# A change to a kernel

A Trainium2 kernel in Tile. Each change is traced through the code before it is run; then its result is given, and at the end why.

## The inputs

From the reference program:

~~~python
D_MODEL = 1024
BATCH = 1
SEQ = 256
DEPTH = 1
N_MIXERS = 4
NORM_EPS = 1e-6
NEG_INF = -1e30
F32 = jnp.float32
MOBA_HEADS = 16
MOBA_HEAD_DIM = D_MODEL // MOBA_HEADS
MOBA_BLOCK = 256
MOBA_TOPK = 3
MOBA_Q_CHUNK = 16
RWKV_HEAD_DIM = 64
RWKV_HEADS = D_MODEL // RWKV_HEAD_DIM
RWKV_DECAY_LORA = 64
RWKV_AAA_LORA = 64
RWKV_GATE_LORA = 160
RWKV_GN_EPS = 64e-5
RWKV_N_MIX = 6
SSD_D_INNER = 2 * D_MODEL
SSD_HEAD_DIM = 64
SSD_HEADS = SSD_D_INNER // SSD_HEAD_DIM
SSD_GROUPS = 4
SSD_STATE = 128
SSD_CONV = 4
SSD_CHUNK = 128
SSD_CONV_DIM = SSD_D_INNER + 2 * SSD_GROUPS * SSD_STATE
SSD_IN_DIM = SSD_D_INNER + SSD_CONV_DIM + SSD_HEADS
SSD_NORM_EPS = 1e-5
CONF_KERNEL = 31
CONF_LN_EPS = 1e-5
D_FF = 2816
FFN_CONV = 3
kernel_name = 'hybrid_moba_rwkv7_ssd_conformer'
~~~

The reference program's inputs, by name, type and shape:

~~~text
x: float32 [1, 256, 1024]
norm_mix: float32 [1, 1024]
norm_ffn: float32 [1, 1024]
norm_final: float32 [1024]
ffn_w_up: float32 [1, 1024, 5632]
ffn_conv_w: float32 [1, 3, 5632]
ffn_conv_b: float32 [1, 5632]
ffn_w_down: float32 [1, 2816, 1024]
moba_w_qkv: float32 [1, 1024, 3072]
moba_w_o: float32 [1, 1024, 1024]
rwkv_mu: float32 [0, 6, 1024]
rwkv_w_rkv: float32 [0, 3, 1024, 1024]
rwkv_w0: float32 [0, 1024]
rwkv_w1: float32 [0, 1024, 64]
rwkv_w2: float32 [0, 64, 1024]
rwkv_a0: float32 [0, 1024]
rwkv_a1: float32 [0, 1024, 64]
rwkv_a2: float32 [0, 64, 1024]
rwkv_g1: float32 [0, 1024, 160]
rwkv_g2: float32 [0, 160, 1024]
rwkv_k_k: float32 [0, 1024]
rwkv_k_a: float32 [0, 1024]
rwkv_r_k: float32 [0, 16, 64]
rwkv_gn_w: float32 [0, 1024]
rwkv_gn_b: float32 [0, 1024]
rwkv_w_o: float32 [0, 1024, 1024]
ssd_w_in: float32 [0, 1024, 5152]
ssd_conv_w: float32 [0, 4, 3072]
ssd_conv_b: float32 [0, 3072]
ssd_dt_bias: float32 [0, 32]
ssd_a_log: float32 [0, 32]
ssd_d: float32 [0, 32]
ssd_norm_w: float32 [0, 2048]
ssd_w_out: float32 [0, 2048, 1024]
conf_w_pw1: float32 [0, 1024, 2048]
conf_b_pw1: float32 [0, 2048]
conf_dw_w: float32 [0, 31, 1024]
conf_dw_b: float32 [0, 1024]
conf_ln_w: float32 [0, 1024]
conf_ln_b: float32 [0, 1024]
conf_w_pw2: float32 [0, 1024, 1024]
conf_b_pw2: float32 [0, 1024]
~~~

## The kernel

This version passes the check below.

~~~python
from contextlib import ExitStack
import concourse.bass as bass
import concourse.tile as tile
from concourse import mybir
from concourse._compat import with_exitstack
F32 = mybir.dt.float32
F32R = mybir.dt.float32r
BF16 = mybir.dt.bfloat16
AF = mybir.ActivationFunctionType
ALU = mybir.AluOpType
AX = mybir.AxisListType
P = 128
S = 256
D = 1024
KT = D // P
NP = 8
DFF = 2816
NC = DFF // P
EPS = 1e-6
NPRM = 16 + 4 * 44
NEG = -1e30
BIG = 3e38
QSCALE = 0.125
START = [
    "QH1", "HV0", "HV1", "QL1", "LV0", "SS0", "V0", "LV1", "SS1", "QH0", "RS", "V1", "HQ0", "BC", "V2", "KF0", "KF1",
    "KH0", "QL0", "KL0", "HQ1", "LQ0", "V3", "LQ1", "VH1", "VH0", "VL1", "VL0"
]
LAST = [
    "KH-", "Ha0", "W0", "QL-", "OL-", "Hb1", "KL-", "La0", "SC", "MX", "Hw30", "Lb1", "Ha1", "E0", "E1", "La1",
    "RC", "N1", "TR6", "TH6", "TL6", "W2", "W1", "Hb0", "Lw30", "N0", "PV6", "Hw50", "TR7", "W3", "Lb0", "Hw40",
    "Lw40", "TH7", "TL7", "OH6", "Hw60", "Lw50", "OL6", "PV7", "OH7", "OL7", "Hc0", "Hw70", "Lw60", "Lc0", "W4",
    "Lw70"
]
SCHED = [
    ("OL", 1), ("KH", 1), ("QL", 1), ("H0", 0), ("KL", 1), ("L0", 0), ("A", 0), ("TR", 0), ("H1", 0),
    ("SC", 0), ("TH", 0), ("MX", 0), ("E0", 0), ("E1", 0), ("TL", 0), ("RC", 0), ("QH", 0), ("L1", 0),
    ("N0", 0), ("B", 0), ("KF", 0), ("N1", 0), ("H2", 0), ("PV", 0), ("OH", 0), ("L2", 0)
]
@with_exitstack
def hybrid_layer(ctx: ExitStack, tc: tile.TileContext, a):
    nc = tc.nc
    pe, dve, act, pool = nc.tensor, nc.vector, nc.scalar, nc.gpsimd
    cst = ctx.enter_context(tc.tile_pool(name="cst", bufs=1))
    wp = ctx.enter_context(tc.tile_pool(name="wp", bufs=1))
    wk = ctx.enter_context(tc.tile_pool(name="wk", bufs=2))
    ps = ctx.enter_context(tc.tile_pool(name="ps", bufs=1, space=bass.MemoryType.PSUM))
    ctx.enter_context(tc.manual_schedule())
    def f32(t):
        return t.bitcast(F32)
    def psA():
        return ps.tile([P, 512], F32, name="psA", tag="A", bufs=4)
    def psS(i):
        return ps.tile([P, 512], F32, name=f"psS{i}", tag=f"S{i}")
    def psT():
        return ps.tile([P, 2, 512], F32, name="psT", tag="T")
    ones = cst.tile([P, P], F32, name="ones")
    pool.memset(ones, 1.0)
    ident = cst.tile([P, P], F32, name="ident")
    pool.affine_select(out=ident, in_=ones, pattern=[[-1, P]], compare_op=ALU.is_equal,
                       fill=0.0, base=0, channel_multiplier=1)
    mask = cst.tile([P, S], F32, name="mask")
    pool.memset(mask, 0.0)
    pool.affine_select(out=mask[:, P:S], in_=mask[:, P:S], pattern=[[-1, P]], compare_op=ALU.is_ge,
                       fill=NEG, base=0, channel_multiplier=1)
    neghalf = cst.tile([P, 2], F32, name="neghalf")
    pool.memset(neghalf, -0.5)
    pads = [[cst.tile([P, S + 2], F32, name=f"pad{i}{g}") for g in range(2)] for i in range(2)]
    for i in range(2):
        for g in range(2):
            pool.memset(pads[i][g][:, 0:2], 0.0)
    KMh = [cst.tile([P, 2, S], F32R, name=f"KMh{i}") for i in range(2)]
    KMl = [cst.tile([P, 2, S], F32R, name=f"KMl{i}") for i in range(2)]
    for i in range(2):
        for t in (KMh[i], KMl[i]):
            pool.memset(f32(t[64:P, 0, :]), 0.0)
            pool.memset(f32(t[0:64, 1, :]), 0.0)
    x_sb = cst.tile([P, 2, D], F32, name="x_sb")
    head = cst.tile([P, NPRM + 3 * KT * S], F32, name="head")
    prm = head[:, :NPRM]
    first = head[:, NPRM:].rearrange("p (i k s) -> p i k s", i=3, k=KT)
    XTr = first[:, 0]
    x1 = XTr.rearrange("p (t k) s -> p t (k s)", t=2)
    XT = cst.tile([P, KT, 2, S], F32R, name="XT")
    XTh, XTl = XT[:, :, 0, :], XT[:, :, 1, :]
    R = cst.tile([P, S], F32, name="R")
    st = cst.tile([P, 32], F32, name="st")
    nc.sync.dma_start(head[:, NPRM - 16:NPRM + S], a["head"][:, NPRM - 16:])
    nc.scalar.dma_start(first[:, 1, 0, :], a["first"][:, 0, 1, :])
    nc.sync.dma_start(first[:, 2, 0, :], a["first"][:, 0, 2, :])
    for k in range(1, KT):
        if k < 3:
            nc.sync.dma_start(first[:, 0:2, k, :], a["first"][:, k, 0:2])
            nc.sync.dma_start(first[:, 2, k, :], a["first"][:, k, 2])
        else:
            nc.sync.dma_start(first[:, :, k, :], a["first"][:, k])
    act.activation(st[:, 31:32], neghalf[:, 0:1], AF.Exp)
    wps = psA()
    warm = nc.const_aps.tensor(1.0, [P, 512], BF16)
    for i in range(8):
        pe.matmul(wps, warm[:, :P], warm, start=True, stop=True)
    flat = head[:, NPRM:].rearrange("p (i c) -> p i c", i=3)
    raws = [flat[:, 1], flat[:, 2]] + [wp.tile([P, 2048], F32, name=f"raw{i}") for i in range(2)]
    free = [2, 3]
    def hi2():
        return wp.tile([P, 2048], F32R, name="whi", tag="whi", bufs=2)
    def lo2():
        return wp.tile([P, 2048], F32R, name="wlo", tag="wlo", bufs=2)
    def raw1():
        return wp.tile([P, 1024], F32, name="rawd", tag="rawd", bufs=3)
    def hi1():
        return wp.tile([P, 1024], F32R, name="dhi", tag="dhi", bufs=3)
    def lo1():
        return wp.tile([P, 1024], F32R, name="dlo", tag="dlo", bufs=3)
    live = {2048: 0, 1024: 0}
    cap = {2048: 4, 1024: 3}
    pumping = [None]
    class Unit:
        def __init__(self, src, size, pieces):
            self.src, self.size, self.n, self.left, self.hi = src, size, pieces, pieces, None
        def load(self, pieces=1):
            if self.size == 2048:
                self.slot = free.pop(0)
            self.raw = raws[self.slot] if self.size == 2048 else raw1()
            live[self.size] += 1
            w = self.size // pieces
            for i in range(pieces):
                nc.sync.dma_start(self.raw[:, i * w:(i + 1) * w], self.src[:, i * w:(i + 1) * w])
            return self
        def alloc(self, hi=None, lo=None):
            if hi is not None:
                self.hi, self.lo = hi, lo
                return
            self.hi = hi2() if self.size == 2048 else hi1()
            self.lo = lo2() if self.size == 2048 else lo1()
        def sl(self, i):
            w = self.size // self.n
            return slice(i * w, (i + 1) * w)
        def hi_cols(self, c):
            act.activation(self.hi[:, c], self.raw[:, c], AF.Copy)
        def lo_cols(self, c):
            dve.tensor_sub(self.lo[:, c], self.raw[:, c], f32(self.hi[:, c]))
        def split_hi(self, i):
            if self.hi is None:
                self.alloc()
            self.hi_cols(self.sl(i))
        def split_lo(self, i):
            self.lo_cols(self.sl(i))
            self.left -= 1
            if not self.left:
                self.done()
        def done(self):
            if self.size == 2048:
                free.append(self.slot)
            live[self.size] -= 1
            if pumping[0]:
                pumping[0]()
        def split(self, i):
            self.split_hi(i)
            self.split_lo(i)
        def v(self, t, k):
            return t.rearrange("p (k c) -> p k c", k=k)
    QK = [Unit(a["wqk"][j - 2] if j > 1 else None, 2048, 2) for j in range(NP)]
    VW = [Unit(a["wv"][i], 2048, 2) for i in range(4)]
    WO = [Unit(a["wo"][j], 1024, 1) for j in range(NP)]
    UP = [Unit(a["wup"][c], 2048, 2) for c in range(NC)]
    DN = [Unit(a["wdn"][c], 1024, 1) for c in range(NC)]
    for j in range(2):
        QK[j].slot = j
        live[2048] += 1
    VW[0].load(2)
    nc.sync.dma_start(head[:, :NPRM - 16], a["head"][:, :NPRM - 16])
    VW[1].load(2)
    for t in range(2):
        nc.sync.dma_start(x_sb[:, t, :], a["x"][t * P:(t + 1) * P, :])
    cw = prm[:, 0:132].rearrange("p (j c) -> p j c", j=3)
    cb = prm[:, 132:176]
    g1 = prm[:, 176:184]
    g2 = prm[:, 184:192]
    def mm3(out, l, r, first, last):
        (lh, ll), (rh, rl) = l, r
        pe.matmul(out, lh, rh, start=first, stop=False)
        pe.matmul(out, lh, rl, start=False, stop=False)
        pe.matmul(out, ll, rh, start=False, stop=last)
    def gain_hi(k, src, g):
        act.activation(XTh[:, k, :], src, AF.Copy, scale=g[:, k:k + 1])
    def gain_lo(k, src, g):
        dve.scalar_tensor_tensor(XTl[:, k, :], src, g[:, k:k + 1], f32(XTh[:, k, :]),
                                 op0=ALU.mult, op1=ALU.subtract)
    def proj(out, unit, k, off):
        h, l = unit.v(unit.hi, KT), unit.v(unit.lo, KT)
        mm3(out[:, :S], (h[:, k, off:off + P], l[:, k, off:off + P]), (XTh[:, k, :], XTl[:, k, :]),
            k == 0, k == KT - 1)
    def ssq(src, col, junk):
        act.activation(junk, src, AF.Square, accum_out=st[:, col:col + 1])
    def rstd(cin, cout, n=1):
        dve.tensor_scalar(st[:, cin:cin + n], st[:, cin:cin + n], 1.0 / D, EPS, op0=ALU.mult, op1=ALU.add)
        pool.tensor_tensor(st[:, cout:cout + n], st[:, cin:cin + n], neghalf[:, :n], op=ALU.pow)
    def bcast_R(c, alloc):
        rp = alloc()
        for t in range(2):
            pe.transpose(rp[:, t * P:(t + 1) * P], st[:, c + t:c + t + 1].to_broadcast([P, P]), ident)
        act.activation(R, rp[:, :S], AF.Copy)
    Vh = wp.tile([P, 2, D], F32R, name="Vh")
    Vl = wp.tile([P, 2, D], F32R, name="Vl")
    OTh = wp.tile([P, NP, S], F32R, name="OTh")
    OTl = wp.tile([P, NP, S], F32R, name="OTl")
    qps, kps, SP, PR, PT, OP = {}, {}, {}, {}, {}, {}
    KF, QH, QL = {}, {}, {}
    rows = [slice(0, 64), slice(64, P)]
    def q_hi(j):
        QH[j] = wk.tile([P, S], F32R, name="QH", tag="mh", bufs=3)
        act.activation(QH[j], qps[j][:, :S], AF.Copy)
    def q_lo(j):
        QL[j] = wk.tile([P, S], F32R, name="QL", tag="ml", bufs=3)
        dve.tensor_sub(QL[j], qps[j][:, :S], f32(QH[j]))
    def k_evac(j):
        KF[j] = wk.tile([P, S], F32, name="KF", tag="QT")
        dve.tensor_mul(KF[j], kps[j][:, :S], R)
    def k_hi(j):
        for h in range(2):
            act.activation(KMh[j % 2][rows[h], h, :], KF[j][rows[h], :], AF.Copy)
    def k_lo(j):
        for h in range(2):
            dve.tensor_sub(KMl[j % 2][rows[h], h, :], KF[j][rows[h], :], f32(KMh[j % 2][rows[h], h, :]))
    def scores(j):
        kh, kl = KMh[j % 2], KMl[j % 2]
        SP[j] = []
        for t in range(2):
            q, n = slice(t * P, (t + 1) * P), (t + 1) * P
            SP[j].append(psS(t)[:, :2 * n].rearrange("p (h s) -> p h s", h=2))
            mm3(SP[j][t], (QH[j][:, q], QL[j][:, q]), (kh[:, :, :n], kl[:, :, :n]), True, True)
    mx, sm = {}, {}
    def softmax_dve(j):
        PR[j] = wk.tile([P, 2, 384], F32, name="PR")
        mx[j] = wk.tile([P, 4], F32, name="mx")
        for t in range(2):
            c = slice(0, P) if t == 0 else slice(P, P + S)
            for h in range(2):
                dve.tensor_tensor_reduce(PR[j][:, h, c], SP[j][t][:, h, :], mask[:, P:S] if t == 0 else mask,
                                         st[:, 4 + t:5 + t], BIG, ALU.add, ALU.min,
                                         mx[j][:, 2 * t + h:2 * t + h + 1])
    def softmax_exp(j, t):
        if t == 0:
            sm[j] = wk.tile([P, 8], F32, name="sm")
        c = slice(0, P) if t == 0 else slice(P, P + S)
        for h in range(2):
            i = 2 * t + h
            act.activation(PR[j][:, h, c], PR[j][:, h, c], AF.Exp, scale=-1.0,
                           bias=mx[j][:, i:i + 1], accum_out=sm[j][:, i:i + 1])
    def softmax_recip(j):
        dve.reciprocal(sm[j][:, 4:8], sm[j][:, 0:4])
    def softmax_norm(j, t):
        for h in range(2):
            r = sm[j][:, 4 + 2 * t + h:5 + 2 * t + h]
            if t == 0:
                act.activation(PR[j][:, h, 0:P], PR[j][:, h, 0:P], AF.Copy, scale=r)
            else:
                dve.tensor_scalar(PR[j][:, h, P:P + S], PR[j][:, h, P:P + S], r, None, op0=ALU.mult)
    def transp(j):
        PT[j] = psT()
        for h in range(2):
            for b in range(3):
                pe.transpose(PT[j][:, h, b * P:(b + 1) * P], PR[j][:, h, b * P:(b + 1) * P], ident)
    pth, ptl = {}, {}
    def pt_hi(j):
        pth[j] = wk.tile([P, 2, 384], F32R, name="pth", bufs=1)
        ptl[j] = wk.tile([P, 2, 384], F32R, name="ptl", bufs=1)
        act.activation(pth[j], PT[j][:, :, 0:384], AF.Copy)
    def pt_lo(j):
        dve.tensor_sub(ptl[j], PT[j][:, :, 0:384], f32(pth[j]))
    def pv(j, alloc=None):
        OP[j] = (alloc or psA)()
        o = OP[j].rearrange("p (h q) -> p h q", h=2)
        OP[j] = o
        c = slice(j * P, (j + 1) * P)
        mm3(o, (Vh[:, 0, c], Vl[:, 0, c]), (pth[j][:, :, 0:S], ptl[j][:, :, 0:S]), True, False)
        mm3(o[:, :, P:S], (Vh[:, 1, c], Vl[:, 1, c]), (pth[j][:, :, S:384], ptl[j][:, :, S:384]), False, True)
    def o_hi(j):
        for h in range(2):
            r = slice(64 * h, 64 * h + 64)
            act.activation(OTh[r, j, :], OP[j][r, h, :], AF.Copy)
    def o_lo(j):
        for h in range(2):
            r = slice(64 * h, 64 * h + 64)
            dve.tensor_sub(OTl[r, j, :], OP[j][r, h, :], f32(OTh[r, j, :]))
    def v_mm(half, part, vp, ts=(0, 1), kks=range(4)):
        u = VW[2 * half + part]
        h, l = u.v(u.hi, 4), u.v(u.lo, 4)
        for t in ts:
            for kk in kks:
                k = 4 * part + kk
                tk = slice(t * P, (t + 1) * P)
                mm3(vp[t], (XTh[:, k, tk], XTl[:, k, tk]), (h[:, kk, :], l[:, kk, :]), k == 0, k == KT - 1)
    def v_hi(half, vp, t):
        c = slice(half * 512, (half + 1) * 512)
        act.activation(Vh[:, t, c], vp[t], AF.Copy, scale=st[:, 2 + t:3 + t])
    def v_lo(half, vp, t):
        c = slice(half * 512, (half + 1) * 512)
        dve.scalar_tensor_tensor(Vl[:, t, c], vp[t], st[:, 2 + t:3 + t], f32(Vh[:, t, c]),
                                 op0=ALU.mult, op1=ALU.subtract)
    def qproj(j):
        qps[j] = psA()
        for k in range(KT):
            proj(qps[j], QK[j], k, 0)
    def kproj(j):
        kps[j] = psA()
        for k in range(KT):
            proj(kps[j], QK[j], k, P)
    for j in range(2):
        qps[j], kps[j] = psA(), psA()
        QK[j].alloc()
    for k in range(KT):
        c = slice(S * k, S * k + S)
        if k == 0:
            dve.tensor_scalar(XTh[:, k, :], XTr[:, k, :], g1[:, k:k + 1], None, op0=ALU.mult)
        else:
            gain_hi(k, XTr[:, k, :], g1)
        for j in range(2):
            act.activation(QK[j].hi[:, c], first[:, 1 + j, k, :], AF.Copy)
        gain_lo(k, XTr[:, k, :], g1)
        for j in range(2):
            dve.tensor_sub(QK[j].lo[:, c], first[:, 1 + j, k, :], f32(QK[j].hi[:, c]))
        outs = [(o[j], QK[j], off) for j in range(2) for o, off in ((qps, 0), (kps, P))]
        for some in ((outs[:2], outs[2:]) if k < 3 else (outs,)):
            for o, u, off in some:
                pe.matmul(o[:, :S], u.v(u.hi, KT)[:, k, off:off + P], XTh[:, k, :], start=k == 0, stop=False)
            for o, u, off in some:
                pe.matmul(o[:, :S], u.v(u.hi, KT)[:, k, off:off + P], XTl[:, k, :], start=False, stop=False)
            for o, u, off in some:
                pe.matmul(o[:, :S], u.v(u.lo, KT)[:, k, off:off + P], XTh[:, k, :], start=False, stop=k == KT - 1)
    QK[0].done()
    QK[1].done()
    VW[0].alloc(OTh.rearrange("p j s -> p (j s)"), OTl.rearrange("p j s -> p (j s)"))
    for i in range(2):
        VW[0].split(i)
    t01 = psT()
    vp = [t01[:, 0, :], t01[:, 1, :]]
    def halves(u, key):
        return {f"{n}{key}{i}": (lambda f=f, i=i: f(i)) for n, f in (("H", u.split_hi), ("L", u.split_lo)) for i in range(u.n)}
    def scales():
        rstd(0, 2, 2)
        dve.tensor_scalar(st[:, 4:6], st[:, 2:4], -QSCALE, None, op0=ALU.mult)
    start = {"V0": lambda: v_mm(0, 0, vp), "V1": lambda: v_mm(0, 1, vp, (0,), (0, 1)), "V2": lambda: v_mm(0, 1, vp, (0,), (2, 3)),
             "V3": lambda: v_mm(0, 1, vp, (1,)), "KH0": lambda: k_hi(0), "KL0": lambda: k_lo(0),
             "RS": scales, "BC": lambda: bcast_R(2, lambda: psS(0)), **halves(VW[1], "V"), **halves(QK[2], "Q")}
    for i in range(2):
        start |= {f"QH{i}": lambda i=i: q_hi(i), f"QL{i}": lambda i=i: q_lo(i), f"KF{i}": lambda i=i: k_evac(i),
                  f"SS{i}": lambda i=i: ssq(x_sb[:, i, :], i, x1[:, i, :]),
                  f"VH{i}": lambda i=i: v_hi(0, vp, i), f"VL{i}": lambda i=i: v_lo(0, vp, i)}
    QK[2].load(2)
    for name in START:
        start[name]()
    order = [QK[3], QK[4], QK[5], VW[2], VW[3], QK[6], QK[7]] + WO[:3] + UP[:3] + WO[3:] + [UP[3], DN[0]]
    for c in range(4, NC):
        order += [UP[c], DN[c - 3]]
    order += DN[NC - 3:]
    def pump():
        while order and live[order[0].size] < cap[order[0].size]:
            order.pop(0).load()
    pumping[0] = pump
    pump()
    def steps(a_mm, b_mm, j, s_j, t_j, nxt):
        nxt = [(u, i) for u in nxt for i in range(u.n)]
        d = {"A": a_mm, "B": b_mm, "SC": lambda: scores(s_j), "MX": lambda: softmax_dve(s_j),
             "E0": lambda: softmax_exp(s_j, 0), "E1": lambda: softmax_exp(s_j, 1),
             "RC": lambda: softmax_recip(s_j), "N0": lambda: softmax_norm(s_j, 0), "N1": lambda: softmax_norm(s_j, 1),
             "KH": lambda: k_hi(s_j + 1), "KL": lambda: k_lo(s_j + 1)}
        for n, (u, i) in enumerate(nxt):
            d[f"H{n}"], d[f"L{n}"] = (lambda u=u, i=i: u.split_hi(i)), (lambda u=u, i=i: u.split_lo(i))
        if j is not None:
            d |= {"QH": lambda: q_hi(j), "QL": lambda: q_lo(j), "KF": lambda: k_evac(j)}
        if t_j is not None:
            d |= {"TR": lambda: transp(t_j), "TH": lambda: pt_hi(t_j), "TL": lambda: pt_lo(t_j), "PV": lambda: pv(t_j),
                  "OH": lambda: o_hi(t_j), "OL": lambda: o_lo(t_j)}
        return d
    ticks = [{}]
    def tick(*args):
        ticks.append(steps(*args))
        for name, lag in SCHED:
            ticks[-1 - lag].get(name, lambda: None)()
    def qk_tick(j, *args):
        tick(lambda: qproj(j), lambda: kproj(j), j, *args)
    qk_tick(2, 0, None, [QK[3]])
    qk_tick(3, 1, 0, [QK[4]])
    qk_tick(4, 2, 1, [QK[5]])
    qk_tick(5, 3, 2, [VW[2]])
    vp = [psA(), psA()]
    def v1_b():
        v_mm(1, 1, vp)
        for t in range(2):
            v_hi(1, vp, t)
            v_lo(1, vp, t)
    for i in range(2):
        VW[3].split(i)
    tick(lambda: v_mm(1, 0, vp), v1_b, None, 4, 3, [QK[6]])
    qk_tick(6, 5, 4, [QK[7], WO[0]])
    qk_tick(7, 6, 5, [WO[1], WO[2]])
    acc = {}
    for h in range(2):
        for t in range(2):
            acc[t, h] = psA()
    def wo_mm(j, t, half):
        ts = slice(t * P, (t + 1) * P)
        hs = slice(half * 512, (half + 1) * 512)
        mm3(acc[t, half], (OTh[:, j, ts], OTl[:, j, ts]), (WO[j].hi[:, hs], WO[j].lo[:, hs]), j == 0, j == NP - 1)
    def wo_all(j):
        for half in range(2):
            for t in range(2):
                wo_mm(j, t, half)
    def flat2(t):
        return t.rearrange("p a b -> p (a b)")
    def up_alloc(c):
        if c % 4 == 2:
            UP[c].alloc(flat2(Vh), flat2(Vl))
        elif c % 4 == 3:
            UP[c].alloc(flat2(OTh), flat2(OTl))
    def up2():
        up_alloc(2)
        UP[2].split_hi(0)
    last = {f"{k}-": f for k, f in ticks[-1].items()}
    for u, key in [(UP[0], "a"), (UP[1], "b")] + [(WO[i], f"w{i}") for i in range(3, NP)]:
        last |= halves(u, key)
    for i in range(5):
        last[f"W{i}"] = lambda i=i: wo_all(i)
    last |= {"SC": lambda: scores(7), "MX": lambda: softmax_dve(7), "E0": lambda: softmax_exp(7, 0),
             "E1": lambda: softmax_exp(7, 1), "RC": lambda: softmax_recip(7), "N0": lambda: softmax_norm(7, 0),
             "N1": lambda: softmax_norm(7, 1), "Hc0": up2, "Lc0": lambda: UP[2].split_lo(0)}
    for i in (6, 7):
        last |= {f"TR{i}": lambda i=i: transp(i), f"TH{i}": lambda i=i: pt_hi(i), f"TL{i}": lambda i=i: pt_lo(i),
                 f"PV{i}": lambda i=i: pv(i, lambda: psS(i - 6)), f"OH{i}": lambda i=i: o_hi(i), f"OL{i}": lambda i=i: o_lo(i)}
    for name in LAST:
        last[name]()
    gps = {}
    t01 = psT()
    xt = [[t01[:, 0, :], t01[:, 1, :]], [psS(0), psS(1)]]
    def residual(t, half):
        hs = slice(half * 512, (half + 1) * 512)
        dve.tensor_add(x1[:, t, hs], acc[t, half], x_sb[:, t, hs])
    def xtr(half, t):
        v = [b.rearrange("p (k s) -> p k s", k=2) for b in xt[half]]
        for k in range(4):
            pe.transpose(v[k // 2][:, k % 2, t * P:(t + 1) * P], x1[:, t, (4 * half + k) * P:(4 * half + k + 1) * P], ident)
    def xsplit(half, ks):
        v = [b.rearrange("p (k s) -> p k s", k=2) for b in xt[half]]
        for k in ks:
            gain_hi(4 * half + k, v[k // 2][:, k % 2, :], g2)
        for k in ks:
            gain_lo(4 * half + k, v[k // 2][:, k % 2, :], g2)
    def wide(c):
        return 3 <= c < NC - 1
    def up(c, g, ks):
        if (c, g) not in gps:
            gps[c, g] = psA()
        for k in ks:
            if not wide(c):
                proj(gps[c, g], UP[c], k, g * P)
                continue
            h, l = (UP[c].v(t, KT)[:, k, g * P:(g + 1) * P] for t in (UP[c].hi, UP[c].lo))
            pe.matmul(gps[c, g], h, XT[:, k], start=k == 0, stop=False)
            pe.matmul(gps[c, g][:, :S], l, XTh[:, k, :], start=False, stop=k == KT - 1)
    for t in range(2):
        wo_mm(5, t, 0)
        wo_mm(6, t, 0)
    for t in range(2):
        wo_mm(7, t, 0)
        residual(t, 0)
    wo_mm(5, 0, 1)
    xtr(0, 0)
    wo_mm(6, 0, 1)
    xtr(0, 1)
    wo_mm(7, 0, 1)
    xsplit(0, (0, 1))
    residual(0, 1)
    xsplit(0, (2, 3))
    UP[2].split_hi(1)
    ssq(x1[:, 0, :], 8, x_sb[:, 0, :])
    for j in (5, 6, 7):
        wo_mm(j, 1, 1)
    residual(1, 1)
    UP[2].split_lo(1)
    xtr(1, 0)
    up(0, 0, range(4))
    xtr(1, 1)
    up(0, 1, range(4))
    up(1, 0, range(4))
    xsplit(1, (0, 1))
    xsplit(1, (2, 3))
    ssq(x1[:, 1, :], 9, x_sb[:, 1, :])
    rstd(8, 10, 2)
    for k in range(4, KT):
        up(0, 0, (k,))
        up(0, 1, (k,))
    bcast_R(10, lambda: psT()[:, 0, :])
    up(1, 0, range(4, KT))
    up(1, 1, range(KT))
    gF = [wk.tile([P, 512], F32, name=f"gF{i}", tag="PR") for i in range(2)]
    for i in range(2):
        nc.scalar.dma_start(gF[i], bass.AP(tensor=a["gF"].tensor, offset=a["gF"].offset + 512 * i, ap=[[0, P], [1, 512]]))
    def fold():
        for i in range(2):
            act.activation(gF[i], gF[i], AF.Copy, scale=32.0)
    y = {}
    mh, ml = {}, {}
    def scale_r(c, g):
        u, v = pads[c % 2][g][:, 2:S + 2], gps[c, g]
        if wide(c):
            act.activation(u, v[:, S:], AF.Copy)
            dve.tensor_add(u, v[:, :S], u)
            dve.tensor_mul(u, u, R)
        else:
            dve.tensor_mul(u, v[:, :S], R)
    def center(c, g):
        y[c, g] = wk.tile([P, S], F32, name=f"y{g}", tag=f"y{g}")
        act.activation(y[c, g], pads[c % 2][g][:, 2:S + 2], AF.Identity, scale=cw[:, 2, g * NC + c:g * NC + c + 1],
                       bias=cb[:, g * NC + c:g * NC + c + 1])
    def conv(c, g, j):
        col = g * NC + c
        dve.scalar_tensor_tensor(y[c, g], pads[c % 2][g][:, j:j + S], cw[:, j, col:col + 1], y[c, g],
                                 op0=ALU.mult, op1=ALU.add)
    def down(c, t, lo, hi):
        ts = slice(t * P, (t + 1) * P)
        mm3(da[t][lo // 512], (mh[c][:, ts], ml[c][:, ts]), (DN[c].hi[:, lo:hi], DN[c].lo[:, lo:hi]),
            c == 0, c == (NC - 4 if t and lo else NC - 1))
    def down_t(c, t):
        down(c, t, 0, 512)
        down(c, t, 512, D)
    def last_chain(c):
        sact = wk.tile([P, S], F32, name="sact", tag="QT")
        act.activation(sact, y[c, 0], AF.Silu)
        m = wk.tile([P, S], F32, name="m", tag="KT")
        y[c, 1] = wk.tile([P, S], F32, name="y1", tag="y1")
        mh[c] = wk.tile([P, S], F32R, name="mh", tag="mh", bufs=3)
        ml[c] = wk.tile([P, S], F32R, name="ml", tag="ml", bufs=3)
        pad, col = pads[c % 2][1], NC + c
        dve.tensor_mul(pad[:, 2:S + 2], gps[c, 1][:, :S], R)
        w, bias = cw[:, 2, col:col + 1], cb[:, col:col + 1]
        dve.tensor_scalar(y[c, 1][:, :P], pad[:, 2:2 + P], w, bias, op0=ALU.mult, op1=ALU.add)
        act.activation(y[c, 1][:, P:], pad[:, 2 + P:2 + S], AF.Identity, scale=w, bias=bias)
        for t in range(2):
            s, at = slice(t * P, (t + 1) * P), lambda j: slice(t * P + j, (t + 1) * P + j)
            for j in (1, 0):
                dve.scalar_tensor_tensor(y[c, 1][:, s], pad[:, at(j)], cw[:, j, col:col + 1], y[c, 1][:, s],
                                         op0=ALU.mult, op1=ALU.add)
            dve.tensor_mul(m[:, s], sact[:, s], y[c, 1][:, s])
            dve.tensor_copy(mh[c][:, s], m[:, s])
            dve.tensor_sub(ml[c][:, s], m[:, s], f32(mh[c][:, s]))
    for c in range(NC):
        lone, nu = c == NC - 1, UP[c + 3] if c + 3 < NC else None
        if c > 1:
            up(c, 0, range(KT))
        if c == 5:
            fold()
        if not lone:
            DN[c].split_hi(0)
        else:
            scale_r(c, 0)
            center(c, 0)
            DN[c].split_lo(0)
            conv(c, 0, 1)
            conv(c, 0, 0)
        if c > 1:
            up(c, 1, range(KT))
        if lone:
            last_chain(c)
            continue
        scale_r(c, 0)
        scale_r(c, 1)
        center(c, 0)
        center(c, 1)
        if nu:
            up_alloc(c + 3)
            nu.split_hi(0)
        if 0 < c < NC - 1:
            DN[c].split_lo(0)
        for j in (1, 0):
            conv(c, 0, j)
            conv(c, 1, j)
        sact = wk.tile([P, S], F32, name="sact", tag="QT")
        act.activation(sact, y[c, 0], AF.Silu)
        if nu:
            nu.split_hi(1)
            nu.split_lo(0)
        m = wk.tile([P, S], F32, name="m", tag="KT")
        dve.tensor_mul(m, sact, y[c, 1])
        mh[c] = wk.tile([P, S], F32R, name="mh", tag="mh", bufs=3)
        ml[c] = wk.tile([P, S], F32R, name="ml", tag="ml", bufs=3)
        act.activation(mh[c], m, AF.Copy)
        if nu:
            nu.split_lo(1)
        dve.tensor_sub(ml[c], m, f32(mh[c]))
        if c == 0:
            DN[c].split_lo(0)
        if c == NC - 2:
            DN[c + 1].alloc(hi2()[:, :D], lo2()[:, :D])
            DN[c + 1].split_hi(0)
        if c == 2:
            t01 = psT()
            da = [[t01[:, 0, :], t01[:, 1, :]], [psS(0), psS(1)]]
        if 2 <= c < NC - 1:
            for t in range(2):
                down_t(c - 2, t)
    c0, c1, c2 = NC - 3, NC - 2, NC - 1
    junk = XT.rearrange("p k i s -> p (k i s)")
    halves = [slice(0, 512), slice(512, D)]
    def last_add(t, hs, src):
        dve.tensor_add(x1[:, t, hs], src, x1[:, t, hs])
    def last_ssq(t, hs, col):
        act.activation(junk[:, hs], x1[:, t, hs], AF.Square, accum_out=st[:, col:col + 1])
    def gains(t, half, eng=dve):
        eng.tensor_mul(x_sb[:, t, halves[half]], x1[:, t, halves[half]], gF[half])
    def scaled(t, hs):
        act.activation(x_sb[:, t, hs], x_sb[:, t, hs], AF.Copy, scale=st[:, 14 + t:15 + t])
    def rsqrt(t, col):
        pool.tensor_tensor(st[:, 14 + t:15 + t], st[:, col:col + 1], neghalf[:, :1], op=ALU.pow)
    def out(eng, t, hs):
        eng.dma_start(a["out"][t * P:(t + 1) * P, hs], x_sb[:, t, hs])
    down_t(c0, 0)
    down_t(c1, 0)
    for h in range(2):
        pe.matmul(da[0][h], mh[c2][:, :P], DN[c2].hi[:, halves[h]], start=False, stop=False)
        pe.matmul(da[0][h], mh[c2][:, :P], DN[c2].lo[:, halves[h]], start=False, stop=False)
        pe.matmul(da[0][h], ml[c2][:, :P], DN[c2].hi[:, halves[h]], start=False, stop=True)
    for h in range(2):
        last_add(0, halves[h], da[0][h])
        last_ssq(0, halves[h], 16 + h)
        if h == 0:
            gains(0, 0, pool)
    q = [slice(512, 768), slice(768, D)]
    last_add(1, halves[1], da[1][1])
    own = [psA(), psA()]
    def down_own(i):
        for c in (c0, c1, c2):
            mm3(own[i][:, :256], (mh[c][:, P:], ml[c][:, P:]), (DN[c].hi[:, q[i]], DN[c].lo[:, q[i]]), c == c0, c == c2)
    dve.tensor_scalar(st[:, 20:21], st[:, 16:17], st[:, 17:18], D * EPS, op0=ALU.add, op1=ALU.add)
    rsqrt(0, 20)
    for c in (c0, c1, c2):
        down(c, 1, 0, 512)
    last_add(1, halves[0], da[1][0])
    last_ssq(1, halves[0], 18)
    down_own(0)
    last_add(1, q[0], own[0][:, :256])
    last_ssq(1, q[0], 19)
    gains(0, 1)
    down_own(1)
    last_add(1, q[1], own[1][:, :256])
    dve.tensor_scalar(st[:, 21:22], st[:, 18:19], st[:, 19:20], D * EPS, op0=ALU.add, op1=ALU.add)
    dve.tensor_tensor_reduce(R, x1[:, 1, q[1]], x1[:, 1, q[1]], 1.0, st[:, 21:22], ALU.mult, ALU.add, st[:, 22:23])
    rsqrt(1, 22)
    for h in range(2):
        scaled(0, halves[h])
        out(nc.sync, 0, halves[h])
    gains(1, 0)
    gains(1, 1)
    scaled(1, slice(0, 384))
    out(nc.scalar, 1, slice(0, 384))
    dve.tensor_scalar(x_sb[:, 1, 384:], x_sb[:, 1, 384:], st[:, 15:16], None, op0=ALU.mult)
    out(nc.sync, 1, slice(384, D))
def kernel(**inputs):
    import numpy as np
    import concourse.bacc as bacc
    from concourse.bass_utils import run_bass_kernel_spmd
    def rows(w, cols):
        n = w.shape[1] // cols
        return w.reshape(KT, P, n, cols).transpose(2, 1, 0, 3)
    x = np.asarray(inputs["x"])[0]
    wqkv = np.asarray(inputs["moba_w_qkv"])[0]
    wup = np.asarray(inputs["ffn_w_up"])[0]
    prm = np.concatenate([
        np.asarray(inputs["ffn_conv_w"])[0].reshape(3 * 2 * NC, P), np.asarray(inputs["ffn_conv_b"])[0].reshape(2 * NC, P),
        np.asarray(inputs["norm_mix"])[0].reshape(KT, P), np.asarray(inputs["norm_ffn"])[0].reshape(KT, P)], axis=0).T
    xT = x.T.reshape(KT, P, S).transpose(1, 0, 2).reshape(P, KT * S)
    wqk = np.concatenate([rows(wqkv[:, :D], P), rows(wqkv[:, D:2 * D], P)], axis=3)
    arrays = {
        "x": x,
        "head": np.concatenate([prm, xT[:, :S]], axis=1),
        "first": np.stack([xT.reshape(P, KT, S), wqk[0], wqk[1]], axis=2),
        "wqk": wqk[2:].reshape(NP - 2, P, 2048),
        "wv": wqkv[:, 2 * D:].reshape(2, 4, P, 2, 512).transpose(3, 0, 2, 1, 4).reshape(4, P, 2048),
        "wo": np.asarray(inputs["moba_w_o"])[0].reshape(NP, P, D),
        "wup": np.concatenate([rows(wup[:, :DFF], P), rows(wup[:, DFF:], P)], axis=3).reshape(NC, P, 2048),
        "wdn": np.asarray(inputs["ffn_w_down"])[0].reshape(NC, P, D),
        "gF": np.asarray(inputs["norm_final"]),
    }
    arrays = {f"in_{k}": np.ascontiguousarray(v) for k, v in arrays.items()}
    nc = bacc.Bacc("TRN2", target_bir_lowering=False, num_devices=1)
    aps = {k[3:]: nc.dram_tensor(k, v.shape, mybir.dt.from_np(v.dtype), kind="ExternalInput").ap()
           for k, v in arrays.items()}
    aps["out"] = nc.dram_tensor("out", (S, D), F32, kind="ExternalOutput").ap()
    with tile.TileContext(nc) as tc:
        hybrid_layer(tc, aps)
    r = run_bass_kernel_spmd(nc, [arrays], core_ids=[0])
    return r.results[0]["out"].reshape(1, S, D)
~~~

## The check

Each version is built for the chip and then run in the instruction-level simulator with its race detector on. The run must end, and the outputs must be finite and agree with the reference within bounds. A version can fail by a data race, a semaphore race, a deadlock, NaN or inf, wrong values, a read of memory that it has not written, or a refusal by the build. The simulator fills memory that was never written with NaN and refuses most reads of bytes that still belong to an earlier tile. Tile gives a tile its slot at its first write; tiles of one tag take their slots in the order in which the code first writes them, while other ready work may be reordered; a deadlock over slots is found when the kernel is built.

## Change 1, to the kernel above

~~~diff
--- before.py
+++ after.py
@@ -527,6 +527,7 @@
     def last_chain(c):
         sact = wk.tile([P, S], F32, name="sact", tag="QT")
         act.activation(sact, y[c, 0], AF.Silu)
+        act.activation(st[:, 31:32], ones[:, 0:1], AF.Sqrt)
         m = wk.tile([P, S], F32, name="m", tag="KT")
         y[c, 1] = wk.tile([P, S], F32, name="y1", tag="y1")
         mh[c] = wk.tile([P, S], F32R, name="mh", tag="mh", bufs=3)
@@ -623,8 +624,7 @@
     for h in range(2):
         last_add(0, halves[h], da[0][h])
         last_ssq(0, halves[h], 16 + h)
-        if h == 0:
-            gains(0, 0, pool)
+        gains(0, h, pool)
     q = [slice(512, 768), slice(768, D)]
     last_add(1, halves[1], da[1][1])
     own = [psA(), psA()]
@@ -640,17 +640,17 @@
     down_own(0)
     last_add(1, q[0], own[0][:, :256])
     last_ssq(1, q[0], 19)
-    gains(0, 1)
+    gains(1, 0)
     down_own(1)
     last_add(1, q[1], own[1][:, :256])
     dve.tensor_scalar(st[:, 21:22], st[:, 18:19], st[:, 19:20], D * EPS, op0=ALU.add, op1=ALU.add)
     dve.tensor_tensor_reduce(R, x1[:, 1, q[1]], x1[:, 1, q[1]], 1.0, st[:, 21:22], ALU.mult, ALU.add, st[:, 22:23])
-    rsqrt(1, 22)
     for h in range(2):
         scaled(0, halves[h])
         out(nc.sync, 0, halves[h])
-    gains(1, 0)
+    act.activation(st[:, 23:24], st[:, 22:23], AF.Sqrt)
     gains(1, 1)
+    dve.reciprocal(st[:, 15:16], st[:, 23:24])
     scaled(1, slice(0, 384))
     out(nc.scalar, 1, slice(0, 384))
     dve.tensor_scalar(x_sb[:, 1, 384:], x_sb[:, 1, 384:], st[:, 15:16], None, op0=ALU.mult)
~~~

### Trace

1. The diff, hunk by hunk.
   - `last_chain`: adds `act.activation(st[:, 31:32], ones[:, 0:1], AF.Sqrt)` after the Silu; touches `st` column 31 and `ones`.
   - Tail loop: `gains(0, h, pool)` now runs for h = 0 and 1, so `x_sb[:, 0, 512:1024]` is written by pool, from `x1` and `gF[1]`.
   - `gains(0, 1)` on dve becomes `gains(1, 0)`, moved up; it writes `x_sb[:, 1, 0:512]` from `x1[:, 1, 0:512]` and `gF[0]`.
   - `rsqrt(1, 22)` goes; act Sqrt of column 22 into 23 and dve reciprocal of 23 into `st[:, 15:16]` come in; the late `gains(1, 0)` goes.

2. Column 31. Its other writer is `act.activation(st[:, 31:32], neghalf[:, 0:1], AF.Exp)`, also on act. Nothing reads column 31 in the printed lines. `ones` is filled by `pool.memset(ones, 1.0)`. Sqrt(1) is finite. Both operands are [P, 1] F32 in SBUF, legal for ScalarE. Write after write on one engine is tracked by Tile.

3. Does the Sqrt disturb activation tables? Later act functions are Identity (`y[c,1][:, P:]`), Square and Copy. The Trainium skill says that the compiler back end puts a load before every activation that needs one, so a set switch costs time and not values.

4. `gains(0, 1, pool)`: does it read finished data? In trip h = 1, `last_add(0, halves[1], da[0][1])` writes `x1[:, 0, 512:1024]` on dve, `last_ssq` reads it on act, then pool reads it. Program order puts the write first, and Tile emits the semaphore from dve to pool. Operands `x_sb`, `x1` and `gF` are all SBUF, so pool touches no PSUM. `gF[1]` was folded by act at c = 5, with `AF.Copy, scale=32.0`.

5. Does `gF` survive until then? Its tag is "PR" with 2 slots; the last `PR[j]` is j = 7, and `gF[0]`, `gF[1]` take both slots. No later "PR" tile is allocated, so nothing replaces them.

6. Was the old `x_sb[:, 0, 512:]` still wanted? `residual(0, 1)` read it, and `ssq(x1[:, 0, :], 8, x_sb[:, 0, :])` wrote it as junk on act long before. The reader afterwards is `scaled(0, halves[1])` on act, which waits for pool by Tile.

7. `gains(1, 0)` early: it reads `x1[:, 1, 0:512]`. Its writer is `last_add(1, halves[0], da[1][0])`, which precedes `down_own(0)`, so the sum is final. `down(c, 1, 0, 512)` runs for c0, c1, c2 before it, stop flagged at NC - 1. The output `x_sb[:, 1, 0:512]` is next read by `scaled(1, slice(0, 384))` and the dve scaling of 384 onward, both still later. Between them nothing else writes that region.

8. `gains(1, 1)` reads `x1[:, 1, 512:]`: q[0] and q[1] are added before it, and it stays on dve. Unchanged content.

9. The scale for t = 1. Column 22 is the accumulator of the tensor_tensor_reduce: column 21 plus the sum of squares of q[1]. Column 21 is column 18 + column 19 + D * EPS. Before: 22 to the power -0.5. Now: sqrt into 23, reciprocal into 15. Same value. Is column 23 free? Columns used are 0-5, 8-11, 14-22 and 31; 23 lies inside the 32 and is first written by the new Sqrt before the reciprocal reads it.

10. Precision and sign: the argument is at least D * EPS, about 1e-3, hence positive, so no NaN. The Trainium skill gives Sqrt a loose generation budget of 65536 ULP, but 58 ULP measured; 58 ULP is about 7e-6 relative. At the full budget it would be about 0.8 percent. The simulator's Sqrt is likely near exact, so the error is small. The reciprocal is on VectorE, the path the skill prefers.

11. Order of column 15. Readers are `scaled(1, slice(0, 384))` as a pointer scale on act and the dve tensor_scalar; both come after the reciprocal in code. The old pool write of column 15 is gone, and no other line writes it: `rsqrt(0, 20)` writes column 14. Tile orders dve to act, and the same-engine dve read after write as well.

12. Could the manual schedule deadlock? Act issues `scaled(0, …)` waiting on pool (gains then rsqrt(0)), then Sqrt waiting on dve's reduce. Dve's reduce waits on PE's `own[1]` and on act's `last_ssq(1, q[0], 19)`, which precedes both in act's order. Pool's second gains waits only on dve's add, ahead of rsqrt(0). dve's reciprocal waits on act's Sqrt, and act needs nothing later of dve before it. No cycle. No pool tag gains a tile.

13. Weighing: no hunk leaves an unwritten or stale byte. The riskiest new access is `st[:, 23:24]`, closed by the Sqrt that writes it directly before `dve.reciprocal(st[:, 15:16], st[:, 23:24])`. The remaining doubt is the Sqrt accuracy against the unseen bounds. Forecast: the version passes.

Verdict before the run: it passes the check (chance of passing: 93 in 100).

### Result

The version passed the check. It also gave the right result on a Trainium2 chip.

## Why change 1 passed

A near version read memory that it had not written, or went out of bounds:

~~~text
RuntimeError: Attempt to read data for sbuf tensor st_104 (id: 22) accessed memory that's uninitialized
~~~

From that version to this one:

~~~diff
--- before.py
+++ after.py
@@ -528,5 +528,5 @@
         sact = wk.tile([P, S], F32, name="sact", tag="QT")
         act.activation(sact, y[c, 0], AF.Silu)
-        act.activation(st[:, 31:32], st[:, 16:17], AF.Sqrt, scale=0.0)
+        act.activation(st[:, 31:32], ones[:, 0:1], AF.Sqrt)
         m = wk.tile([P, S], F32, name="m", tag="KT")
         y[c, 1] = wk.tile([P, S], F32, name="y1", tag="y1")
~~~

The added warm-up Sqrt is the easiest place to break. It sits in `last_chain`, called inside the column loop for the last trip, well before the tail writes most of its statistics. Its result goes to `st[:, 31:32]`, which no printed line reads, so only its operand matters.

The near version read `st[:, 16:17]` with `scale=0.0`. Column 16 is first written by `last_ssq(0, halves[0], 16 + h)` at h = 0, after the loop. No earlier printed line writes that column, and `st` is never filled as a whole. A zero scale does not remove the read. The message names sbuf tensor `st_104` as uninitialized; it does not name the instruction, but that operand is the only line that differs.

This version reads `ones[:, 0:1]`, filled by `pool.memset(ones, 1.0)` at the start of the kernel, so the operand is defined and finite. The deciding rule, that unwritten bytes may as a rule not be read, comes from the check and the message.

The tail Sqrt keeps to the same rule: `st[:, 22:23]` is written by the `tensor_tensor_reduce` first, and `st[:, 23:24]` is written by Sqrt before the reciprocal reads it.

The trace in hindsight. The trace reached the outcome for the right cause. Step 2 decided it: it named the writer of `ones` before the warm-up reads it; step 9 did the same for columns 22 and 23.

Step 3 is false in "Later act functions are Identity (`y[c,1][:, P:]`), Square and Copy": the tail also runs a Sqrt from column 22 into 23. Step 12 is false in "Pool's second gains waits only on dve's add": its operands also depend on act, through the fold that wrote `gF[1]` and the `ssq` that last wrote `x_sb[:, 0, 512:]`. Both come earlier, so no cycle follows. Step 13 is loose in "directly before": `gains(1, 1)` stands between the Sqrt and the reciprocal in the code, though it does not touch column 23.

Step 10 guessed at "The simulator's Sqrt is likely near exact"; the simulator and chip results settle that the accuracy suffices for the check's bounds on these inputs.

To carry over. When a dummy activation is added ahead of its real use, check that its input was written earlier in the code, because a zero scale still reads an F32 operand.
